# A change to a kernel

A Trainium2 kernel in raw Bass. Each change is traced through the code before it is run; then its result is given, and at the end why.

## The inputs

From the reference program:

~~~python
D_MODEL = 1024
BATCH = 1
SEQ = 256
DEPTH = 2
MIX_WIDTH = D_MODEL
HEAD_DIM = 64
ATTN_WIDTH = D_MODEL // 2
N_Q_HEADS = ATTN_WIDTH // HEAD_DIM
N_KV_HEADS = N_Q_HEADS // 4
KV_WIDTH = N_KV_HEADS * HEAD_DIM
WINDOW = 128
BLOCK = 128
ROPE_THETA = 500000.0
ROPE_DIM = HEAD_DIM // 4
CONV_WIDTH = D_MODEL // 4
CONV_K = 3
POOL_WIDTH = D_MODEL // 4
POOL_WINDOWS = (2, 4, 8, 16)
POOL_GROUP = POOL_WIDTH // len(POOL_WINDOWS)
IN_WIDTH = ATTN_WIDTH + 2 * KV_WIDTH + 3 * CONV_WIDTH + POOL_WIDTH
IN_SPLITS = (ATTN_WIDTH,
             ATTN_WIDTH + KV_WIDTH,
             ATTN_WIDTH + 2 * KV_WIDTH,
             ATTN_WIDTH + 2 * KV_WIDTH + CONV_WIDTH,
             ATTN_WIDTH + 2 * KV_WIDTH + 2 * CONV_WIDTH,
             ATTN_WIDTH + 2 * KV_WIDTH + 3 * CONV_WIDTH)
PEER_HEADS = 8
PEER_NKEYS = 128
PEER_EXPERTS = PEER_NKEYS * PEER_NKEYS
PEER_QDIM = 256
PEER_TOPK = 16
PEER_CHUNK = 128
EPS = 1e-6
MASK_VALUE = -1e30
DEPTH_2 = 1
MIX_WIDTH_2 = D_MODEL
def setup_inputs(seed=0):
    out = dict(first_inputs(seed))
    for name, value in second_inputs(seed + 1).items():
        if name != "x":
            out[name + "_2"] = value
    return out
def setup_inputs(seed=0):
    import zlib
    import numpy as np
    out = dict(_drawn_inputs(seed))
    spreads = {}
    factors = {'norm1_g': 3.465,
     'norm2_g': 3.67,
     'q_norm_g': 8.0,
     'k_norm_g': 8.0,
     'attn_sink': 8.0,
     'mix_norm_w_2': 2.824,
     's5_lambda_re_2': 64.0,
     's5_lambda_im_2': 37.752,
     's5_log_dt_2': 38.032,
     's5_b_re_2': 52.384,
     's5_b_im_2': 52.056,
     's5_c_re_2': 54.224,
     's5_c_im_2': 52.008,
     'ssd_conv_b_2': 6.32,
     'ssd_d_2': 168.807,
     'ssd_norm_w_2': 4.289,
     'xa_norm_w_2': 8.0,
     'mem_norm_w_2': 8.0,
     'ffn_norm_w_2': 4.759,
     'ffn_conv_b_2': 33.946,
     'final_norm_w_2': 21.977}
    for name, (base, spread) in spreads.items():
        noise = np.random.default_rng([zlib.crc32(name.encode()), seed]).standard_normal(out[name].shape)
        drawn = base * np.exp(spread * noise) if base else spread * noise
        out[name] = __import__('jax').numpy.asarray(drawn.astype(out[name].dtype))
    for name, factor in factors.items():
        out[name] = (out[name] * factor).astype(out[name].dtype)
    return out
~~~

## The kernel

This version passes the check below. Parts that the changes do not touch are left out, as marked.

~~~python
import math
from contextlib import ExitStack
import concourse.bass as bass
from concourse import mybir
ALU = mybir.AluOpType
ACT = mybir.ActivationFunctionType
F32 = mybir.dt.float32
F32R = mybir.dt.float32r
I32 = mybir.dt.int32
U32 = mybir.dt.uint32
AX_X = mybir.AxisListType.X
P = 128
T = 256
TT = T // P
D = 1024
KD = D // P
DEPTH = 2
EPS = 1e-6
NEG = -1e30
SLOTS = 8
HIGHS = 4
U_PARAMS, N_PARAMS = 0, 2
U_ADA, N_ADA = 2, 16
U_IN, N_IN = 18, 14
U_ADB, N_ADB = 32, 32
U_OUT, N_OUT = 64, 8
U_WQ, N_WQ = 72, 16
U_EXP, N_EXP = 88, 256
PER_LAYER = U_EXP + N_EXP
BASE2 = DEPTH * PER_LAYER
# ... lines 31 to 35 left out
UNITS = BASE2 + UNITS2
PAIRS = 64
AHEAD = 22
AHEAD_PICK = 11
L_N1, L_N2, L_BADA, L_QG, L_KG, L_CONV, L_PSC, L_SINK = 0, 8, 16, 64, 65, 66, 72, 74
L_COLS = 90
# ... lines 42 to 46 left out
W_MIX, W_XA, W_MEM, W_FFN, W_FIN = (_cols(8) for _ in range(5))
# ... lines 48 to 53 left out
C_ID, C_ONE, C_BLK, C_ROT, C_TRI, C_CAUS = (_cols(128) for _ in range(6))
# ... lines 55 to 66 stand in the diff
    def mark(self, ins, name):
# ... lines 68 to 72 left out
    def wait(self, name, value):
        self.eng.wait_ge(self.sems(name), value)
def program(nc, wstream, consts, mixconst, crow, xT, memT, pos, vec2, s5b, s5c, wglu, wdt, out):
    ctx = ExitStack()
    with ctx:
# ... lines 78 to 84 left out
        AR = sb("arena", [P, P * T])
        def rounded(at, *shape):
            return nc.alloc_sbuf_tensor_at(f"part_at_{at}", [P, *shape], F32R, offset=arena_at + 4 * at)[:, :, :]
        RING, RING_LO = two("ring", [P, SLOTS, D])
        H, H_LO = two("normed", [P, KD, T])
        WK, WK_LO = two("work", [P, 2, D])
        HOT = nc.alloc_sbuf_tensor_at("one_hots", [P, HIGHS, D], F32, offset=-(-nc.sbuf_base // 32) * 32)
        RING_HI = sb("ring_hi", [P, HIGHS, D], F32R)
        H32 = WK[:, :, :].rearrange("p a (k t) -> p (a k) t", t=T)
        STAGE = HOT[:, HIGHS - 1, :].rearrange("p (s c) -> p s c", s=2)
        H_HI = sb("normed_hi", [P, KD, T], F32R)
        X = sb("residual", [P, KD, T])
        CST = sb("consts_sb", [P, C_COLS])
        LV = sb("layer_vectors", [P, L_COLS])
        PK = sb("pool_and_keys", [P, 512])
        MOD = sb("modulation", [P, 48])
        S1G = sb("scale_gain", [P, 16])
        RS = sb("rstd", [P, 3, T])
        COSSIN = sb("rope", [P, 2, T])
# ... lines 104 to 109 stand in the diff
        pool_of = [ctx.enter_context(nc.semaphore(f"stage{i}")) for i in range(120)]
        named = {}
        def S(name):
            if name not in named:
                named[name] = pool_of[len(named)]
            return named[name]
# ... lines 116 to 132 left out
        class Arena:
            def __init__(self):
                self.at = 0
            def __call__(self, *shape, dt=F32):
# ... lines 137 to 141 left out
                v = AR[:, o:o + n]
# ... lines 143 to 149 left out
            def split(self, *shape):
                here = self.at
                full = self(*shape)
# ... lines 153 to 172 stand in the diff
            return base + (u + 1)
        class Tiles:
# ... lines 175 to 183 left out
            def linear(self, pe, base, u0, n, hi, lo, s0):
                for i in range(n):
                    b = self.bank(pe)
                    pe.wait_ge(S("split"), s0 + i + 1)
                    unit_product(pe, PS[:, b, 0:T], u0 + i, hi, lo).then_inc(units_used, 1)
        def parts_of(u):
            return RING_HI[:, u % HIGHS, :], RING_LO[:, u % SLOTS, :]
        def unit_product(pe, dst, u, hi, lo):
            w_hi, w_lo = parts_of(u)
            for k in range(KD):
                o = slice(k * P, (k + 1) * P)
                pe.matmul(dst, w_hi[:, o], hi[:, k, :], start=(k == 0), stop=False)
                pe.matmul(dst, w_hi[:, o], lo[:, k, :], start=False, stop=False)
                mm = pe.matmul(dst, w_lo[:, o], hi[:, k, :], start=False, stop=(k == KD - 1))
            return mm
        def unit_spread(pe, u, hi, lo, first, last):
            w_hi, w_lo = parts_of(u)
            for k in range(KD):
                o = slice(k * P, (k + 1) * P)
                dst = PS[:, 4 + k // 2, (k % 2) * T:(k % 2 + 1) * T]
                pe.matmul(dst, w_hi[:, o], hi, start=(first and k % 2 == 0), stop=False, skip_group_check=True)
# ... lines 205 to 207 left out
        def split_high(act, base, u, fresh):
            arrived(act.eng, base, u)
            if not fresh:
                act.eng.wait_ge(units_used, base + (u - HIGHS + 1))
            act.mark(act.eng.activation(RING_HI[:, u % HIGHS, :], RING[:, u % SLOTS, :], ACT.Copy), "high")
        def split_low(v, u, n):
            v.wait("high", n + 1)
            v.mark(v.eng.tensor_tensor(RING_LO[:, u % SLOTS, :], RING[:, u % SLOTS, :],
                                       RING_HI[:, u % HIGHS, :].bitcast(F32), ALU.subtract), "split")
        def operand_high(act, hi, full, n, ready, name):
            for k in range(n):
                act.wait(ready, k + 1)
# ... lines 220 to 272 left out
        with nc.Block() as block:
            @block.sync
            def _(sp):
                sp.dma_start(CST[:, :], consts).then_inc(S("inputs"), 16)
# ... lines 277 to 283 stand in the diff
                v.wait("inputs", 48)
# ... lines 285 to 289 left out
            def _(sc):
# ... lines 291 to 293 left out
                act(sc.activation(COSSIN[:, 1, :], red, ACT.Sin), "tables")
# ... lines 295 to 301 stand in the diff
            INV_CNT = a(2, T)
            Z = a(14, T)
            SQ = a(KD, T)
            QSQ, QVAR, QN, QR, QT = (a(5, T) for _ in range(5))
# ... lines 306 to 311 left out
            PU, P2, P4, P8, P16 = (a(2, T + 16) for _ in range(5))
            PL = a(2, T)
            MIX, MIX_LO, MIX_HI = a.split(8, T)
# ... lines 315 to 323 stand in the diff
                    pool.memset(CU, 0.0).then_inc(S("cleared"), 1)
                    pool.memset(PU, 0.0).then_inc(S("cleared"), 1)
                @block.tensor
                def _(pe):
                    pe.wait_ge(units_used, base + N_PARAMS)
# ... lines 329 to 335 stand in the diff
                        pe.matmul(PS[:, b, 0:T], blk64, QSQ[:, i, :], start=True, stop=True)\
# ... lines 337 to 347 left out
                    for hh in range(8):
                        j, half = hh // 2, hh % 2
# ... lines 350 to 362 left out
                    for hh in range(8):
                        b = tiles.bank(pe)
                        for kt in range(TT):
                            for qt in range(TT):
                                mm = pe.transpose(PS[:, b, kt * T + qt * P:kt * T + (qt + 1) * P],
                                                  SC[:, 2 * hh + qt, kt * P:(kt + 1) * P], ident)
# ... lines 369 to 378 left out
                        mm.then_inc(S("attended"), 1)
# ... lines 380 to 386 stand in the diff
                    arrived(sc, base, 0)
                    sc.activation(LV[:, :], RING[:, 0, 0:L_COLS], ACT.Copy).then_inc(units_used, 1)
                    arrived(sc, base, 1)
# ... lines 390 to 407 stand in the diff
                    act(sc.activation(QVAR, QVAR, ACT.Sqrt), "qk_rstd")
                    act.wait("maxes", 2)
                    act(sc.activation(ESK, ESK, ACT.Exp), "sink_exp")
                    for i in range(16):
# ... lines 412 to 418 stand in the diff
                    for j in range(4):
# ... lines 420 to 452 stand in the diff
                    for i in range(5):
                        v.wait("qk_sums", i + 1)
# ... lines 455 to 468 stand in the diff
                          "bank_emptied")
# ... lines 470 to 473 left out
                    vt = PS[:, b, 0:T].rearrange("p (k h d) -> p k h d", k=2, h=2)
# ... lines 475 to 481 stand in the diff
                                                   PS[:, nxt(), :], 0.125, MASK, ALU.mult, ALU.add), "bank_emptied")
                    v(dve.tensor_reduce(MX, SC, AX_X, ALU.max), "max")
                    v(dve.tensor_tensor(MX, MX, LV[:, L_SINK:L_SINK + 16], ALU.max), "max")
                    v(dve.tensor_scalar(NMX, MX, -1.0, None, ALU.mult), "maxes")
                    v(dve.tensor_tensor(ESK, LV[:, L_SINK:L_SINK + 16], MX, ALU.subtract), "maxes")
                    v(dve.tensor_tensor(CU[:, :, 1:T + 1], Z[:, 10:12, :], Z[:, 6:8, :], ALU.mult), "conv")
                    for i in range(2):
                        w = [LV[:, L_CONV + 2 * n + i:L_CONV + 2 * n + i + 1] for n in range(3)]
# ... lines 490 to 505 left out
                    for i in range(2):
# ... lines 507 to 529 stand in the diff
                    v.wait("mix_high", 1)
                    v.mark(dve.tensor_tensor(MIX_LO[:, 4:8, :], MIX[:, 4:8, :], MIX_HI[:, 4:8, :].bitcast(F32),
                                             ALU.subtract), "mix_low")
                    for j in range(4):
                        v.wait("mix_high", j + 2)
                        v.mark(dve.tensor_tensor(MIX_LO[:, j, :], MIX[:, j, :], MIX_HI[:, j, :].bitcast(F32),
# ... lines 536 to 543 stand in the diff
            end_of_block()
# ... lines 545 to 560 left out
            G = AR[:, :].rearrange("p (i t) -> p i t", i=P)
            HOTS, GROUPS = HIGHS - 1, T // 4
            hot = HOT[:, 0:HOTS, :].rearrange("p s (m t i) -> p s m t i", m=2, t=4)
            def ahead_by(g):
                return 2 * KD * (AHEAD - AHEAD_PICK) * (g + 1) // GROUPS
# ... lines 566 to 577 stand in the diff
                    for q in range(2):
                        sp.wait_ge(S(f"spilled{q}"), 16 * (AHEAD // 2))
                @block.tensor
                def _(pe):
# ... lines 582 to 593 left out
                    for h in range(8):
# ... lines 595 to 601 stand in the diff
                    tiles.n = 0
                    def ahead():
                        for p in range(AHEAD):
# ... lines 605 to 611 stand in the diff
                                                   RING[:, u % SLOTS, k * P:(k + 1) * P], H32[:, k, :],
                                                   start=(k == 0), stop=(k == KD - 1))
                                    if k == KD - 1:
                                        mm.then_inc(units_used, 1)
                                    yield
                    first = ahead()
                    for _ in range(2 * KD * AHEAD_PICK):
                        next(first)
# ... lines 620 to 625 left out
                    for g in range(GROUPS):
# ... lines 627 to 633 left out
                        for _ in range(ahead_by(g) - (ahead_by(g - 1) if g else 0)):
                            next(first)
                    for _ in first:
                        pass
                @block.scalar
                def _(sc):
                    act = Steps(sc, S)
# ... lines 641 to 647 stand in the diff
                        act.wait("key_scored", h + 1)
# ... lines 649 to 664 stand in the diff
                    def by_tile(i, src):
# ... lines 666 to 691 left out
                    while p < AHEAD:
# ... lines 693 to 695 left out
                    act.wait("ahead_gelu", AHEAD)
                @block.gpsimd
                def _(pool):
# ... lines 699 to 704 left out
                def _(dve):
# ... lines 706 to 712 stand in the diff
                        for half in range(2):
# ... lines 714 to 722 left out
                            v.wait("top", v.n["top"])
# ... lines 724 to 730 stand in the diff
                    v.wait("keys_copied", 8)
# ... lines 732 to 763 left out
# ... lines 764 to 769 stand in the diff
                        if p >= 3:
                            sp.wait_ge(S("weighted"), p - 2)
# ... lines 772 to 782 stand in the diff
                        for e in range(2):
                            pe.wait_ge(S("split"), r * SLOTS + (i + e + 1 - V0))
                            unit_product(pe, PS[:, bank, e * T:(e + 1) * T], i + e, H_HI, H_LO)\
                                .then_inc(units_used, 1)
                    def second_product(i, r, s, j, first=False, last=False):
                        pe.wait_ge(S("gated"), j + 1)
                        for e in range(2):
                            pe.wait_ge(S("split"), r * SLOTS + (i + e + 1 - V0))
                            o = slice(e * T, (e + 1) * T)
                            unit_spread(pe, i + e, E_HI[:, s, o], E_LO[:, s, o], first and e == 0, last and e == 1)\
                                .then_inc(units_used, 1)
                    def step(r, q, gelu=True):
                        j = r * 2 + q
                        if gelu:
                            pe.wait_ge(S("gelu_done"), j - AHEAD)
                        first_product(2 + 4 * q, r, 1 - q)
                        second_product(4 + 4 * q, r, q, j)
                    for p in range(AHEAD - 1):
                        second_product(V0 + 2 * p, 0, p % 2, p, first=(p == 0))
                    step(AHEAD // 2 - 1, 1, False)
                    step(AHEAD // 2, 0, False)
                    step(AHEAD // 2, 1)
                    with pe.Fori(AHEAD // 2 + 1, 31) as r:
                        step(r, 0)
                        step(r, 1)
                    step(31, 0)
                    second_product(6, 31, 1, 63, last=True)
# ... lines 810 to 817 stand in the diff
                        sc.wait_ge(S("weighted"), j + 1)
                        sc.activation(E_HI[:, s, :], E[:, s, :], ACT.Copy).then_inc(S("e_high"), 1)
# ... lines 820 to 826 stand in the diff
                        e_high(j, q)
                        high(5 + i, r)
                    for p in range(AHEAD - 1):
                        high(V0 + 2 * p, 0)
                        high(V0 + 2 * p + 1, 0)
                        e_high(p, p % 2)
                    high(4 * AHEAD - 2, 0)
                    high(4 * AHEAD - 1, 0)
                    high(4 * AHEAD, 0)
                    e_high(AHEAD - 1, 1)
                    high(4 * AHEAD + 1, 0)
                    with sc.Fori(AHEAD // 2, 31) as r:
                        step(r, 0)
# ... lines 840 to 846 stand in the diff
                @block.vector
                def _(dve):
                    def low(i, r):
                        dve.wait_ge(S("high"), r * SLOTS + (i + 1 - V0))
                        dve.tensor_tensor(RING_LO[:, i % SLOTS, :], RING[:, i % SLOTS, :],
                                          RING_HI[:, i % HIGHS, :].bitcast(F32), ALU.subtract).then_inc(S("split"), 1)
# ... lines 853 to 859 stand in the diff
                    def weight(j, s):
                        dve.wait_ge(S("gelu_done"), j + 1 - AHEAD)
                        dve.tensor_tensor(E[:, s, :], E[:, s, :],
                                          G[:, bass.ds(j * 2, 2), :].rearrange("p a b -> p (a b)"), ALU.mult)\
                            .then_inc(S("weighted"), 1)
                    def rest(j, s):
# ... lines 866 to 871 stand in the diff
                        weight(j, q)
                        low(3 + i, r)
                        low(4 + i, r)
                        rest(j, q)
                        low(5 + i, r)
                    for p in range(AHEAD - 1):
                        low(V0 + 2 * p, 0)
# ... lines 879 to 906 stand in the diff
# ... lines 907 to 916 left out
        MIX = a(8, T)
# ... lines 918 to 932 left out
        C8 = [a(8) for _ in range(16)]
# ... lines 934 to 939 left out
        HF = AR[:, m_at:m_at + KD * T].rearrange("p (k t) -> p k t", k=KD)
        MIX_HI2 = rounded(seg_at, 8, T)
        MIX_LO = rounded(mix_at, 8, T)
        with nc.Block() as block:
            @block.sync
            def _(sp):
                stream(sp, base, SLOTS, V_XQ + SLOTS)
            @block.gpsimd
            def _(pool):
# ... lines 949 to 951 left out
            def _(pe):
# ... lines 953 to 971 left out
                for j, after in enumerate(S5_AFTER):
                    tiles.linear(pe, base, V_IN + i, after - i, H_HI, H_LO, i)
                    i = after
                    pe.wait_ge(S("bank_emptied"), 1 + j // 4)
                    s5_input(j)
                tiles.linear(pe, base, V_IN + i, N_IN2 - i, H_HI, H_LO, i)
# ... lines 978 to 1039 left out
                tiles.linear(pe, base, V_OUT, 8, MIX_HI2, MIX_LO, N_IN2)
            @block.scalar
            def _(sc):
# ... lines 1043 to 1053 left out
                for i in range(HIGHS):
                    split_high(act, base, V_IN + i, True)
                operand_high(act, H_HI, H, KD, "m_applied", "h_high")
# ... lines 1057 to 1059 left out
                for i in range(N_IN2):
                    sc.wait_ge(units_used, used(base, V_IN + i))
                    dst = ZU[:, i, :] if i < 8 else XP[:, i - 8, 3:3 + T]
                    act.mark(sc.activation(dst, PS[:, nxt(), 0:T], ACT.Copy), "bank_emptied")
                    split_high(act, base, V_IN + i + HIGHS, False)
# ... lines 1065 to 1080 left out
                for i in range(14):
                    act.wait("convolved", i + 1)
                    act.mark(sc.activation(XC[:, i, :], XC[:, i, :], ACT.Silu,
# ... lines 1084 to 1101 left out
            def _(dve):
# ... lines 1103 to 1289 left out
                for i in range(8):
                    if i + HIGHS < 8:
                        split_low(v, V_OUT + i + HIGHS, N_IN2 + i + HIGHS)
                    dve.wait_ge(units_used, used(base, V_OUT + i))
# ... lines 1294 to 1307 left out
        with nc.Block() as block:
            @block.sync
            def _(sp):
                sp.dma_start(MEM, memT).then_inc(S("mem"), 16)
                stream(sp, base, V_XQ + SLOTS, V_FFN + SLOTS)
            @block.tensor
            def _(pe):
# ... lines 1315 to 1323 left out
                for k in range(KD):
# ... lines 1325 to 1333 left out
                    mm.then_inc(units_used, 1)
# ... lines 1335 to 1361 left out
            def _(sc):
# ... lines 1363 to 1373 left out
                for i in range(16):
                    sc.wait_ge(units_used, used(base, V_XQ + i))
# ... lines 1376 to 1380 left out
                sc.wait_ge(units_used, used(base, V_XV + 7))
# ... lines 1382 to 1396 left out
            def _(dve):
# ... lines 1398 to 1429 left out
                for i in range(8):
                    if i + HIGHS < 8:
                        split_low(v, V_XO + i + HIGHS, 24 + i + HIGHS)
                    dve.wait_ge(units_used, used(base, V_XO + i))
# ... lines 1434 to 1442 left out
        with nc.Block() as block:
            @block.sync
            def _(sp):
                stream(sp, base, V_FFN + SLOTS, UNITS2)
                sp.wait_ge(S("final_applied"), KD)
                sp.dma_start(out, H[:, :, :]).then_inc(S("stored"), 16)
                sp.wait_ge(S("stored"), 16)
            @block.gpsimd
            def _(pool):
                pool.memset(GP, 0.0).then_inc(S("cleared"), 1)
            @block.tensor
            def _(pe):
# ... lines 1455 to 1457 left out
                def up(f, u):
                    if f >= 2:
                        pe.wait_ge(S("hidden"), f - 1)
                    for n in range(2):
                        pe.wait_ge(S("split"), u + n - V_FFN + 1)
                        unit_product(pe, PS[:, 2 + f % 2, n * T:(n + 1) * T], u + n, H_HI, H_LO)\
                            .then_inc(units_used, 1)
                    return u + 2
                def down(f, u):
                    pe.wait_ge(S("hidden_low"), f + 1)
                    pe.wait_ge(S("split"), u - V_FFN + 1)
                    unit_spread(pe, u, F_HI[:, f % 2, :], F_LO[:, f % 2, :], f == 0, f == N_FF - 1)\
                        .then_inc(units_used, 1)
# ... lines 1471 to 1479 left out
            def _(sc):
# ... lines 1481 to 1487 left out
                for f in range(N_FF):
                    sc.wait_ge(units_used, used(base, V_FFN + (1 if f == 0 else 3 * f)))
# ... lines 1490 to 1506 left out
            def _(dve):
# ... lines 1508 to 1513 left out
                for f in range(N_FF):
# ... lines 1515 to 1524 left out
                    if f >= 2:
                        dve.wait_ge(units_used, used(base, V_FFN + 3 * (f - 2) + 4))
# ... lines 1527 to 1535 left out
                dve.wait_ge(units_used, used(base, UNITS2 - 1))
# ... lines 1537 to 1570 left out
def kernel(**inputs):
# ... lines 1572 to 1583 left out
    for l in range(DEPTH):
# ... lines 1585 to 1600 left out
        ada = g["w_ada"][l].T.reshape(N_ADA + N_ADB, P, D)
# ... lines 1602 to 1675 left out
~~~

## The check

Each version is built for the chip and then run in the instruction-level simulator with its race detector on. The run must end, and the outputs must be finite and agree with the reference within bounds. A version can fail by a data race, a semaphore race, a deadlock, NaN or inf, wrong values, a read of memory that it has not written, or a refusal by the build. The simulator fills memory that was never written with NaN and refuses most reads of bytes that still belong to an earlier tile.

## Change 1, to the kernel above

~~~diff
--- before.py
+++ after.py
@@ -55,12 +55,34 @@
 C_IOTA, C_I16, C_INV = _cols(128), _cols(16), _cols(1)
 C_COLS = _at
 C_MASK, C_CNT = 0, 512
+HOISTED = 8
+HOIST_AT = 14
 def expert_unit(i):
     if i < 2 * AHEAD:
         return i if i < 2 else 2 * i - 2 - i % 2
     if i < 4 * AHEAD - 2:
         return 4 * ((i - 2 * AHEAD) // 2) + 4 + i % 2
     return i
+def layer_stream(layer):
+    first = layer * PER_LAYER
+    parts = [("params", U_PARAMS, N_PARAMS), ("ada", U_ADA, N_ADA), ("in", U_IN, N_IN),
+             ("adb", U_ADB, N_ADB - HOISTED), ("out", U_OUT, N_OUT), ("wq", U_WQ, N_WQ)]
+    units, place = [], {}
+    for name, u, n in parts:
+        place[name] = len(units)
+        if layer == 0 or name not in ("ada", "adb"):
+            units += range(first + u, first + u + n)
+    place["exp"] = len(units)
+    units += [first + U_EXP + expert_unit(i) for i in range(N_EXP)]
+    return units, place
+def hoisted_units(layer):
+    own = [(layer * PER_LAYER + U_ADB + i, 16 + i) for i in range(N_ADB - HOISTED, N_ADB)]
+    after = (layer + 1) * PER_LAYER
+    rest = [(after + U_ADA + i, i) for i in range(N_ADA)] + [(after + U_ADB + i, 16 + i) for i in range(N_ADB - HOISTED)]
+    return own + rest if layer + 1 < DEPTH else own
+PLACES = [layer_stream(layer) for layer in range(DEPTH)]
+STREAM = [u for units, _ in PLACES for u in units] + list(range(BASE2, UNITS))
+STARTS = [sum(len(units) for units, _ in PLACES[:n]) for n in range(DEPTH + 1)]
 class Steps:
     def __init__(self, eng, sems):
         self.eng, self.sems, self.n = eng, sems, {}
@@ -104,6 +126,7 @@
         J = sb("routes", [P, 3, T])
         PS = ctx.enter_context(nc.psum_tensor("banks", [P, 8, 512], F32))
         SPILL = nc.dram_tensor("spill", (DEPTH, AHEAD, P, 512), F32, kind="Internal").ap()
+        CROW_KEPT = nc.dram_tensor("c_row_kept", (P, D), F32, kind="Internal").ap()
         RAW = [PK[:, 0:512], RS[:, 0:2, :].rearrange("p a t -> p (a t)"), J[:, 0:2, :].rearrange("p a t -> p (a t)")]
         loaded = [ctx.enter_context(nc.semaphore(f"loaded{i}")) for i in range(SLOTS)]
         units_used = ctx.enter_context(nc.semaphore("units_used"))
@@ -153,20 +176,9 @@
                 self.at = here
                 return full, self(*shape, dt=F32R), self(*shape, dt=F32R)
         def stream(sp, base, u0, u1):
-            def one(u, s):
-                sp.wait_ge(units_used, u - (SLOTS - 1))
-                sp.dma_start(RING[:, s, :], wstream[u]).then_inc(loaded[s], 16)
-            n = (u1 - u0) // SLOTS
-            if n > 1:
-                with sp.Fori(0, n) as r:
-                    for s in range(SLOTS):
-                        one(r * SLOTS + (base + u0 + s), (u0 + s) % SLOTS)
-                u0 += n * SLOTS
-            for u in range(u0, u1):
-                one(base + u, u % SLOTS)
-        def stream_experts(sp, base, i):
-            sp.wait_ge(units_used, base + U_EXP + i - (SLOTS - 1))
-            sp.dma_start(RING[:, i % SLOTS, :], wstream[base + U_EXP + expert_unit(i)]).then_inc(loaded[i % SLOTS], 16)
+            for n in range(base + u0, base + u1):
+                sp.wait_ge(units_used, n - (SLOTS - 1))
+                sp.dma_start(RING[:, n % SLOTS, :], wstream[STREAM[n]]).then_inc(loaded[n % SLOTS], 16)
         def arrived(eng, base, u):
             eng.wait_ge(loaded[u % SLOTS], base * (16 // SLOTS) + 16 * (u // SLOTS + 1))
         def used(base, u):
@@ -277,7 +289,7 @@
                 sp.dma_start(X[:, :, :], xT).then_inc(S("inputs"), 16)
                 sp.dma_start(posi, pos).then_inc(S("inputs"), 16)
                 for u in range(SLOTS):
-                    sp.dma_start(RING[:, u, :], wstream[u]).then_inc(loaded[u], 16)
+                    sp.dma_start(RING[:, u, :], wstream[STREAM[u]]).then_inc(loaded[u], 16)
             @block.vector
             def _(dve):
                 v = Steps(dve, S)
@@ -295,7 +307,10 @@
         end_of_block()
         at = {}
         for layer in range(DEPTH):
-            base = layer * PER_LAYER
+            base = STARTS[layer]
+            place = PLACES[layer][1]
+            S_ADA, S_IN, S_ADB, S_OUT, S_WQ, S_EXP = (place[n] for n in ("ada", "in", "adb", "out", "wq", "exp"))
+            S_END = S_EXP + N_EXP
             a = Arena()
             CROW = a(D)
             MASK = a(512)
@@ -315,9 +330,16 @@
             with nc.Block() as block:
                 @block.sync
                 def _(sp):
-                    sp.dma_start(CROW, crow).then_inc(S("c_row"), 16)
+                    if layer == 0:
+                        sp.dma_start(CROW, crow).then_inc(S("c_row"), 16)
                     sp.dma_start(AR[:, D:2 * D], mixconst).then_inc(S("mix_consts"), 16)
-                    stream(sp, base, SLOTS, U_WQ + SLOTS)
+                    if layer == 0:
+                        stream(sp, base, SLOTS, S_IN)
+                        sp.wait_ge(S("c_act"), 1)
+                        sp.dma_start(CROW_KEPT, CROW).then_inc(S("c_row_kept"), 16)
+                    stream(sp, base, max(SLOTS, S_IN if layer == 0 else 0), S_WQ + SLOTS)
+                    if layer == 0:
+                        sp.wait_ge(S("c_row_kept"), 16)
                 @block.gpsimd
                 def _(pool):
                     pool.memset(VP, 0.0).then_inc(S("cleared"), 1)
@@ -329,7 +351,7 @@
                     norm_sum(pe, SQ, KD, "n1")
                     pe.wait_ge(S("h_low"), KD)
                     tiles = Tiles()
-                    tiles.linear(pe, base, U_IN, N_IN, H_HI, H_LO, 0)
+                    tiles.linear(pe, base, S_IN, N_IN, H_HI, H_LO, 0)
                     pe.wait_ge(S("qk_squares"), 1)
                     for i in range(5):
                         b = tiles.bank(pe)
@@ -380,7 +402,7 @@
                     pe.wait_ge(S("conv_mixed"), 2)
                     pe.wait_ge(S("bank_emptied"), tiles.n)
                     pe.wait_ge(S("mix_low"), 5)
-                    tiles.linear(pe, base, U_OUT, N_OUT, MIX_HI, MIX_LO, N_IN)
+                    tiles.linear(pe, base, S_OUT, N_OUT, MIX_HI, MIX_LO, N_IN)
                 @block.scalar
                 def _(sc):
                     act = Steps(sc, S)
@@ -390,18 +412,19 @@
                     sc.activation(PK[:, :], RING[:, 1, 0:512], ACT.Copy).then_inc(units_used, 1)
                     norm_squares(act, X[:, :, :], SQ, "n1")
                     norm_root(act, "n1")
-                    act.wait("c_row", 16)
-                    act(sc.activation(CROW, CROW, ACT.Silu), "c_act")
+                    if layer == 0:
+                        act.wait("c_row", 16)
+                        act(sc.activation(CROW, CROW, ACT.Silu), "c_act")
                     for i in range(HIGHS):
-                        split_high(act, base, U_IN + i, True)
+                        split_high(act, base, S_IN + i, True)
                     operand_high(act, H_HI, H, KD, "n1_applied", "h_high")
                     nxt = Drain(sc)
                     for i in range(N_IN):
-                        sc.wait_ge(units_used, used(base, U_IN + i))
+                        sc.wait_ge(units_used, used(base, S_IN + i))
                         b = nxt()
                         act.mark(sc.activation(Z[:, i, :], PS[:, b, 0:T], ACT.Copy), "bank_emptied")
                         if i + HIGHS < N_IN:
-                            split_high(act, base, U_IN + i + HIGHS, False)
+                            split_high(act, base, S_IN + i + HIGHS, False)
                     act.wait("bank_emptied", N_IN)
                     act(sc.activation(QSQ, Z[:, 0:5, :], ACT.Square), "qk_squares")
                     act.wait("qk_inverse", 1)
@@ -412,7 +435,7 @@
                         act.mark(sc.activation(SC[:, i, :], SC[:, i, :], ACT.Exp, bias=NMX[:, i:i + 1],
                                                accum_out=SUM[:, i:i + 1]), "exps")
                     for i in range(HIGHS):
-                        split_high(act, base, U_OUT + i, False)
+                        split_high(act, base, S_OUT + i, False)
                     act.wait("conv_mixed", 2)
                     act.wait("bank_emptied", at["pool"])
                     act.mark(sc.activation(MIX_HI[:, 4:8, :], MIX[:, 4:8, :], ACT.Copy), "mix_high")
@@ -420,33 +443,38 @@
                         act.wait("bank_emptied", at["attended"] + j + 1)
                         act.mark(sc.activation(MIX_HI[:, j, :], MIX[:, j, :], ACT.Copy), "mix_high")
                     for i in range(HIGHS, N_OUT):
-                        split_high(act, base, U_OUT + i, False)
+                        split_high(act, base, S_OUT + i, False)
                 @block.vector
                 def _(dve):
                     v = Steps(dve, S)
                     dve.wait_ge(units_used, base + N_PARAMS)
                     norm_inverse(v, D, "n1")
-                    v.wait("c_act", 1)
+                    if layer == 0:
+                        v.wait("c_act", 1)
                     def modulation(u0, n, c):
-                        for i in range(n):
+                        for i in range(n if layer == 0 else 0):
                             u = u0 + i
                             arrived(dve, base, u)
                             dve.tensor_tensor_reduce(RING[:, u % SLOTS, :], RING[:, u % SLOTS, :], CROW, 1.0, 0.0,
                                                      ALU.mult, ALU.add, MOD[:, c + i:c + i + 1])\
                                 .then_inc(units_used, 1)
-                    modulation(U_ADA, N_ADA, 0)
-                    dve.wait_ge(units_used, used(base, U_ADA + N_ADA - 1))
-                    v(dve.tensor_tensor(MOD[:, 0:16], MOD[:, 0:16], LV[:, L_BADA:L_BADA + 16], ALU.add), "mod")
+                    modulation(S_ADA, N_ADA, 0)
+                    ready = 16
+                    if layer == 0:
+                        dve.wait_ge(units_used, used(base, S_ADA + N_ADA - 1))
+                    else:
+                        ready = 40
+                    v(dve.tensor_tensor(MOD[:, 0:ready], MOD[:, 0:ready], LV[:, L_BADA:L_BADA + ready], ALU.add), "mod")
                     v(dve.tensor_scalar(S1G[:, 0:8], MOD[:, 8:16], 1.0, None, ALU.add), "mod")
                     v(dve.tensor_tensor(S1G[:, 0:8], S1G[:, 0:8], LV[:, L_N1:L_N1 + 8], ALU.mult), "mod")
                     for i in range(HIGHS):
-                        split_low(v, U_IN + i, i)
+                        split_low(v, S_IN + i, i)
                     norm_apply(v, H[:, :, :], X[:, :, :], S1G[:, 0:8], MOD[:, 0:8], "n1")
                     operand_low(v, H_LO, H, H_HI, KD, "h_high", "h_low")
                     for i in range(HIGHS, N_IN):
-                        split_low(v, U_IN + i, i)
-                    dve.wait_ge(units_used, used(base, U_IN + N_IN - 1))
-                    modulation(U_ADB, 3, 16)
+                        split_low(v, S_IN + i, i)
+                    dve.wait_ge(units_used, used(base, S_IN + N_IN - 1))
+                    modulation(S_ADB, 3, 16)
                     nxt = Drain(dve)
                     nxt.n = N_IN
                     v.n["bank_emptied"] = N_IN
@@ -455,14 +483,14 @@
                         v(dve.tensor_scalar(QVAR[:, i, :], PS[:, nxt(), 0:T], 1.0 / 64, EPS, ALU.mult, ALU.add),
                           "bank_emptied")
                     v(dve.reciprocal(QVAR, QVAR), "qk_inverse")
-                    modulation(U_ADB + 3, 2, 19)
+                    modulation(S_ADB + 3, 2, 19)
                     v.wait("qk_rstd", 1)
                     v(dve.scalar_tensor_tensor(QN[:, 0:4, :], Z[:, 0:4, :], LV[:, L_QG:L_QG + 1], QVAR[:, 0:4, :],
                                                ALU.mult, ALU.mult), "qk_normed")
                     v(dve.scalar_tensor_tensor(QN[:, 4, :], Z[:, 4, :], LV[:, L_KG:L_KG + 1], QVAR[:, 4, :],
                                                ALU.mult, ALU.mult), "qk_normed")
                     v(dve.tensor_tensor(QR, QN, COSSIN[:, 0:1, :].to_broadcast([P, 5, T]), ALU.mult), "qk_cos")
-                    modulation(U_ADB + 5, 1, 21)
+                    modulation(S_ADB + 5, 1, 21)
                     for i in range(5):
                         v.wait("qk_rotated", i + 1)
                         v(dve.tensor_tensor(QT[:, i, :], PS[:, nxt(), 0:T], COSSIN[:, 1, :], ALU.mult),
@@ -475,7 +503,7 @@
                     v(dve.tensor_copy(VP[:, :, 0, 0:64], vt[:, :, 0, :]), "v_padded")
                     v(dve.tensor_copy(VP[:, :, 1, 64:128], vt[:, :, 1, :]), "bank_emptied")
                     v.wait("mix_consts", 16)
-                    modulation(U_ADB + 6, 2, 22)
+                    modulation(S_ADB + 6, 2, 22)
                     for hh in range(8):
                         v.wait("scored", hh + 1)
                         v(dve.scalar_tensor_tensor(SC[:, 2 * hh:2 * hh + 2, :].rearrange("p a b -> p (a b)"),
@@ -507,23 +535,24 @@
                         v.wait("pool_mixed", i + 1)
                         v(dve.tensor_scalar(MIX[:, 6 + i, :], PS[:, nxt(), 0:T], LV[:, L_PSC + i:L_PSC + i + 1],
                                             None, ALU.mult), "bank_emptied")
-                    modulation(U_ADB + 8, 16, 24)
+                    modulation(S_ADB + 8, 16, 24)
                     v.wait("exps", 16)
                     v.wait("sink_exp", 1)
                     v(dve.tensor_tensor(SUM, SUM, ESK, ALU.add), "soft")
                     v(dve.reciprocal(SUM, SUM), "soft")
                     v(dve.tensor_tensor(SC, SC, SUM.unsqueeze(2).to_broadcast([P, 16, T]), ALU.mult), "probs")
                     for hh in range(8):
-                        modulation(U_ADB + 24 + hh, 1, 40 + hh)
                         v.wait("probs_turned", hh + 1)
                         v(dve.tensor_copy(PT[:, hh, :, :].rearrange("p a b -> p (a b)"), PS[:, nxt(), :]),
                           "bank_emptied")
-                    dve.wait_ge(units_used, used(base, U_ADB + N_ADB - 1))
-                    v(dve.tensor_tensor(MOD[:, 16:48], MOD[:, 16:48], LV[:, L_BADA + 16:L_BADA + 48], ALU.add), "mod")
+                    if layer == 0:
+                        dve.wait_ge(units_used, used(base, S_ADB + N_ADB - HOISTED - 1))
+                        v(dve.tensor_tensor(MOD[:, 16:40], MOD[:, 16:40], LV[:, L_BADA + 16:L_BADA + 40], ALU.add),
+                          "mod")
                     v(dve.tensor_scalar(S1G[:, 8:16], MOD[:, 32:40], 1.0, None, ALU.add), "mod")
                     v(dve.tensor_tensor(S1G[:, 8:16], S1G[:, 8:16], LV[:, L_N2:L_N2 + 8], ALU.mult), "mod")
                     for i in range(HIGHS):
-                        split_low(v, U_OUT + i, N_IN + i)
+                        split_low(v, S_OUT + i, N_IN + i)
                     for j in range(4):
                         v.wait("attended", j + 1)
                         v(dve.tensor_copy(MIX[:, j, :], PS[:, nxt(), 0:T]), "bank_emptied")
@@ -536,8 +565,8 @@
                                                  ALU.subtract), "mix_low")
                     for i in range(N_OUT):
                         if i + HIGHS < N_OUT:
-                            split_low(v, U_OUT + i + HIGHS, N_IN + i + HIGHS)
-                        dve.wait_ge(units_used, used(base, U_OUT + i))
+                            split_low(v, S_OUT + i + HIGHS, N_IN + i + HIGHS)
+                        dve.wait_ge(units_used, used(base, S_OUT + i))
                         v.mark(dve.scalar_tensor_tensor(X[:, i, :], PS[:, nxt(), 0:T], col(MOD[:, 16:24], i),
                                                         X[:, i, :], ALU.mult, ALU.add), "bank_emptied")
                     v.wait("bank_emptied", nxt.n)
@@ -566,12 +595,12 @@
             with nc.Block() as block:
                 @block.sync
                 def _(sp):
-                    stream(sp, base, U_WQ + SLOTS, U_EXP)
+                    stream(sp, base, S_WQ + SLOTS, S_EXP)
                     def spill(p):
                         sp.wait_ge(S("ahead_gelu"), p + 1)
                         sp.dma_start(SPILL[layer, p], STAGE[:, p % 2, :]).then_inc(S(f"spilled{p % 2}"), 16)
                     for i in range(2 * AHEAD + SLOTS):
-                        stream_experts(sp, base, i)
+                        stream(sp, base, S_EXP + i, S_EXP + i + 1)
                         if i >= SLOTS + 3 and i % 2:
                             spill((i - SLOTS - 3) // 2)
                     spill(AHEAD - 1)
@@ -595,7 +624,7 @@
                         for i in (2 * h, 2 * h + 1):
                             b = tiles.bank_after(pe, "q_copied")
                             pe.wait_ge(S("split"), i + 1)
-                            unit_product(pe, PS[:, b, 0:T], U_WQ + i, H_HI, H_LO).then_inc(units_used, 1)
+                            unit_product(pe, PS[:, b, 0:T], S_WQ + i, H_HI, H_LO).then_inc(units_used, 1)
                         if h >= 1:
                             keys(h - 1)
                     keys(7)
@@ -605,7 +634,7 @@
                             if p >= 2:
                                 pe.wait_ge(S("ahead_gelu"), p - 1)
                             for e in range(2):
-                                u = U_EXP + 2 * p + e
+                                u = S_EXP + 2 * p + e
                                 arrived(pe, base, u)
                                 for k in range(KD):
                                     mm = pe.matmul(PS[:, 6 + p % 2, e * T:(e + 1) * T],
@@ -641,7 +670,7 @@
                     norm_squares(act, X[:, :, :], SQ, "n2")
                     norm_root(act, "n2")
                     for i in range(HIGHS):
-                        split_high(act, base, U_WQ + i, True)
+                        split_high(act, base, S_WQ + i, True)
                     operand_high(act, H_HI, H32, KD, "n2_applied", "h_high")
                     nxt = Drain(sc)
                     def keys(h):
@@ -649,16 +678,16 @@
                         act.mark(sc.activation(KS[:, 4 * h:4 * h + 4, :].rearrange("p a b -> p (a b)"),
                                                PS[:, h % 2, :], ACT.Copy), "keys_copied")
                     for i in range(N_WQ):
-                        sc.wait_ge(units_used, used(base, U_WQ + i))
+                        sc.wait_ge(units_used, used(base, S_WQ + i))
                         act.mark(sc.activation(Q[:, i, :], PS[:, nxt(), 0:T], ACT.Copy), "q_copied")
                         if i + HIGHS < N_WQ:
-                            split_high(act, base, U_WQ + i + HIGHS, False)
+                            split_high(act, base, S_WQ + i + HIGHS, False)
                         if i % 2 and i >= 3:
                             keys(i // 2 - 1)
                     keys(7)
                     nxt.n = 0
                     def ahead_gelu(p):
-                        sc.wait_ge(units_used, used(base, U_EXP + 2 * p + 1))
+                        sc.wait_ge(units_used, used(base, S_EXP + 2 * p + 1))
                         if p >= 2:
                             sc.wait_ge(S(f"spilled{p % 2}"), 16 * (p // 2))
                         act.mark(sc.activation(STAGE[:, p % 2, :], PS[:, 6 + p % 2, :], ACT.Gelu), "ahead_gelu")
@@ -706,7 +735,7 @@
                     v = Steps(dve, S)
                     norm_inverse(v, D, "n2")
                     for i in range(HIGHS):
-                        split_low(v, U_WQ + i, i)
+                        split_low(v, S_WQ + i, i)
                     norm_apply(v, H32, X[:, :, :], S1G[:, 8:16], MOD[:, 24:32], "n2")
                     operand_low(v, H_LO, H32, H_HI, KD, "h_high", "h_low")
                     def top16(rows, src, val, idx):
@@ -724,7 +753,7 @@
                     for h in range(8):
                         for i in (2 * h, 2 * h + 1):
                             if i + HIGHS < N_WQ:
-                                split_low(v, U_WQ + i + HIGHS, i + HIGHS)
+                                split_low(v, S_WQ + i + HIGHS, i + HIGHS)
                         if h >= 1:
                             v.wait("keys_copied", h)
                             top16(range(4 * h - 4, 4 * h), lambda r: KS[:, r, :], V16, I16)
@@ -764,6 +793,9 @@
             with nc.Block() as block:
                 E, E_LO, E_HI = WK[:, :, 0:512], WK_LO[:, :, 0:512], WK_LO[:, :, 512:1024]
                 V0 = 2 * AHEAD
+                CROWX = AR[:, 0:D]
+                ADAX = [AR[:, D * (b + 1):D * (b + 2)] for b in range(4)]
+                hoisted = hoisted_units(layer)
                 @block.sync
                 def _(sp):
                     def reload(p):
@@ -772,11 +804,26 @@
                         sp.dma_start(RAW[p % 3], SPILL[layer, p]).then_inc(S(f"reloaded{p % 3}"), 16)
                     for p in range(3):
                         reload(p)
-                    for i in range(V0 + SLOTS, 4 * AHEAD + 2):
-                        stream_experts(sp, base, i)
-                        if i > V0 + SLOTS and i % 2:
-                            reload((i - V0 - SLOTS - 1) // 2 + 3)
-                    stream(sp, base, U_EXP + 4 * AHEAD + 2, PER_LAYER + SLOTS)
+                    def hoist(k):
+                        if k == 0:
+                            sp.wait_ge(S("weighted"), 10)
+                            sp.dma_start(CROWX, CROW_KEPT).then_inc(S("c_row"), 16)
+                        if 0 <= k < len(hoisted):
+                            if k >= 4:
+                                sp.wait_ge(S("hoisted"), k - 3)
+                            sp.dma_start(ADAX[k % 4], wstream[hoisted[k][0]]).then_inc(S(f"ada{k % 4}"), 16)
+                    k = 0
+                    for i in range(V0 + SLOTS, N_EXP + SLOTS):
+                        stream(sp, base, S_EXP + i, S_EXP + i + 1)
+                        if i < 4 * AHEAD + 2:
+                            if i > V0 + SLOTS and i % 2:
+                                reload((i - V0 - SLOTS - 1) // 2 + 3)
+                                if i > V0 + SLOTS + 20:
+                                    hoist(k)
+                                    k += 1
+                        elif i % 4 == 1:
+                            hoist(k)
+                            k += 1
                 @block.tensor
                 def _(pe):
                     def first_product(i, r, bank):
@@ -810,8 +857,8 @@
                 @block.scalar
                 def _(sc):
                     def high(i, r):
-                        sc.wait_ge(loaded[i % SLOTS], (base + U_EXP) * 2 + 16 * (i // SLOTS + 1) + 16 * r)
-                        sc.wait_ge(units_used, base + r * SLOTS + (U_EXP + i - HIGHS + 1))
+                        sc.wait_ge(loaded[i % SLOTS], (base + S_EXP) * 2 + 16 * (i // SLOTS + 1) + 16 * r)
+                        sc.wait_ge(units_used, base + r * SLOTS + (S_EXP + i - HIGHS + 1))
                         sc.activation(RING_HI[:, i % HIGHS, :], RING[:, i % SLOTS, :], ACT.Copy)\
                             .then_inc(S("high"), 1)
                     def e_high(j, s):
@@ -820,7 +867,7 @@
                     def step(r, q):
                         j, i = r * 2 + q, 4 * q
                         high(2 + i, r)
-                        sc.wait_ge(units_used, base + U_EXP + r * SLOTS + i)
+                        sc.wait_ge(units_used, base + S_EXP + r * SLOTS + i)
                         sc.activation(E[:, q, :], PS[:, q, :], ACT.Gelu).then_inc(S("gelu_done"), 1)
                         high(3 + i, r)
                         high(4 + i, r)
@@ -840,7 +887,7 @@
                         step(r, 1)
                     step(31, 0)
                     high(6, 31)
-                    sc.wait_ge(units_used, base + U_EXP + 252)
+                    sc.wait_ge(units_used, base + S_EXP + 252)
                     sc.activation(E[:, 1, :], PS[:, 1, :], ACT.Gelu).then_inc(S("gelu_done"), 1)
                     high(7, 31)
                     e_high(63, 1)
@@ -853,7 +900,7 @@
                     def weight_ahead(p):
                         dve.wait_ge(S(f"reloaded{p % 3}"), 16 * (p // 3 + 1))
                         if p >= 2:
-                            dve.wait_ge(units_used, used(base, U_EXP + V0 + 2 * (p - 2) + 1))
+                            dve.wait_ge(units_used, used(base, S_EXP + V0 + 2 * (p - 2) + 1))
                         dve.tensor_tensor(E[:, p % 2, :], RAW[p % 3],
                                           G[:, 2 * p:2 * p + 2, :].rearrange("p a b -> p (a b)"), ALU.mult)\
                             .then_inc(S("weighted"), 1)
@@ -866,6 +913,16 @@
                         dve.wait_ge(S("e_high"), j + 1)
                         dve.tensor_tensor(E_LO[:, s, :], E[:, s, :], E_HI[:, s, :].bitcast(F32), ALU.subtract)\
                             .then_inc(S("gated"), 1)
+                    def modulate(p):
+                        k = p - HOIST_AT
+                        if not 0 <= k < len(hoisted):
+                            return
+                        if k == 0:
+                            dve.wait_ge(S("c_row"), 16)
+                        c = hoisted[k][1]
+                        dve.wait_ge(S(f"ada{k % 4}"), 16 * (k // 4 + 1))
+                        dve.tensor_tensor_reduce(ADAX[k % 4], ADAX[k % 4], CROWX, 1.0, 0.0, ALU.mult, ALU.add,
+                                                 MOD[:, c:c + 1]).then_inc(S("hoisted"), 1)
                     def step(r, q):
                         j, i = r * 2 + q, 4 * q
                         low(2 + i, r)
@@ -879,28 +936,35 @@
                         low(V0 + 2 * p + 1, 0)
                         weight_ahead(p)
                         rest(p, p % 2)
+                        modulate(p)
                     low(4 * AHEAD - 2, 0)
                     weight_ahead(AHEAD - 1)
                     low(4 * AHEAD - 1, 0)
                     low(4 * AHEAD, 0)
                     rest(AHEAD - 1, 1)
                     low(4 * AHEAD + 1, 0)
-                    with dve.Fori(AHEAD // 2, 31) as r:
-                        step(r, 0)
-                        step(r, 1)
+                    modulate(AHEAD - 1)
+                    for r in range(AHEAD // 2, 31):
+                        for q in range(2):
+                            step(r, q)
+                            modulate(2 * r + q)
                     step(31, 0)
+                    dve.wait_ge(S("hoisted"), len(hoisted))
+                    dve.tensor_tensor(MOD[:, 40:48], MOD[:, 40:48], LV[:, L_BADA + 40:L_BADA + 48], ALU.add)\
+                        .then_inc(S("gate2"), 1)
+                    dve.wait_ge(S("gate2"), 1)
                     low(6, 31)
                     weight(63, 1)
                     low(7, 31)
                     rest(63, 1)
-                    dve.wait_ge(units_used, base + PER_LAYER)
+                    dve.wait_ge(units_used, base + S_END)
                     for k in range(KD):
                         i = dve.scalar_tensor_tensor(X[:, k, :], PS[:, 4 + k // 2, (k % 2) * T:(k % 2 + 1) * T],
                                                      MOD[:, 40 + k:41 + k], X[:, k, :], ALU.mult, ALU.add)
                     i.then_inc(S("x_done"), 1)
                     dve.wait_ge(S("x_done"), 1)
             end_of_block()
-        base = BASE2
+        base = STARTS[DEPTH]
         a = Arena()
         V2 = a(W_COLS)
         SB = a(2, 8, P)
~~~

### Trace

1. Inventory, in diff order.
- Constants: `layer_stream`, `hoisted_units`, `PLACES`, `STREAM`, `STARTS` give a compact stream order over an unchanged `wstream`.
- `CROW_KEPT`: new DRAM tensor (P, D).
- `stream`: unrolled, indexed by `STREAM[n]`, slot `n % SLOTS`; `stream_experts` is gone.
- Preload: `STREAM[u]`. `base` becomes `STARTS[layer]`, with `S_*` places.
- Mixer sync: `c_row` load, `CROW_KEPT` store and semaphore `c_row_kept`, for layer 0 only.
- Mixer scalar and vector: Silu and modulation only in layer 0; 24 adb units instead of 32; bias widths 16/40.
- Query block: renamed places.
- Expert block: `CROWX`, `ADAX` over `AR`; semaphores `c_row`, `ada0..3`, `hoisted`, `gate2`; MOD columns; the vector `Fori` is unrolled.
- Second half: `base = STARTS[DEPTH]`.

2. Places. Layer 0: params 0, ada 2, in 18, adb 32 (24 units), out 56, wq 64, exp 80, end 336. Layer 1: params 0, ada 2 (empty), in 2, adb 16 (empty), out 16, wq 24, exp 40, end 296. `STARTS` is 0, 336, 632. Does `base * (16 // SLOTS) + 16 * (u // SLOTS + 1)` still hold? It needs a base divisible by 8: 336 = 42·8, 632 = 79·8. `high` uses `(base + S_EXP) * 2` and slot `i % SLOTS`: 80 and 376 are both multiples of 8. The slot arithmetic agrees everywhere printed.

3. Are all units streamed exactly once? Layer 0: preload 0..7, then 8..17, then 18..71, the query block 72..79 and 80..131 (52 experts), then i = 52..263, reaching 343 = 336+7. Layer 1 starts at its own 8, runs to 31, then 32..39, experts 40..91, then to 303, which is global 639 = 632+7. The second half starts at `SLOTS`. Its last index is 632+UNITS2−1, the last element of `STREAM`. Expert order: the old tail used the identity from i = 90, and `expert_unit` returns i from 86, so the contents agree. Unit n waits for n−7 uses, so unit n−8 has been released.

4. Counts on `units_used`. Layer 0: scalar 2, vector 16, PE 14, vector 24 after `used(base, S_IN + N_IN - 1)`, then PE out. The first out product needs "split", and its `split_low` follows `dve.wait_ge(units_used, used(base, S_ADB + N_ADB - HOISTED - 1))`, value 56. Layer 1: scalar 2, PE waits for base+2, then PE only. Could increments from two engines mix there? No vector increment exists with `range(n if layer == 0 else 0)`.

5. Split buffers. Layer 1 out unit 16 waits for base+13, so unit 12, the previous owner of high slot 0, is done; unit 17 waits for 14, and so on. The fresh splits of units 2..5 begin after the block end. Low slot 0 for unit 16 last held unit 8, also done. Can the scalar engine stall at `split_high(act, base, S_OUT + i, False)` in layer 0? It needs 53..56 uses; `modulation(S_ADB + 8, 16, 24)` stands before `v.wait("exps", 16)`, so the adb units do not depend on that stall.

6. Modulation columns in layer 0: 3+2+1+2+16 = 24 units into columns 16..39. The bias goes to 0:16, then to 16:40 after the count of 56. S1G's 32:40 and the 24:32 used later are inside. Columns 40..47 are read only at the end of the expert block.

7. `CROW_KEPT`. Sync streams to 17 first; unit 17 needs 10 uses, so vector ada work, so `c_act`, so `c_row`, which is issued first. No cycle. The store waits `c_act` 1, after Silu completes, so the activated row is kept. Nothing printed rewrites CROW in the block, and the vector engine only reads it. `sp.wait_ge(S("c_row_kept"), 16)` ends the sync program, so the later DRAM read sees landed data; the Trainium skill's DMA page demands exactly this full count.

8. Overlay on G. G rows are 256 words. CROWX takes rows 0..3, ADAX[0] rows 4..7, ADAX[3] rows 16..19. `weight_ahead(p)` reads rows 2p, 2p+1, so rows 0..19 are read by p = 0..9. `sp.wait_ge(S("weighted"), 10)` precedes every hoist DMA on the same program. Later readers start at row 20. Are the buffers overwritten while in use? For k ≥ 4 sync waits hoisted k−3, meaning tile k−4 has finished its read and in-place write. Each buffer has its own semaphore; the vector wait is 16·(k//4+1), for k = 47 192, its twelfth load.

9. Hoist trips on sync. V0 = 44. Odd i from 73 to 89 give k = 0..8. Then i%4==1 from 93 gives k = 9 + (i−93)/4; k = 47 falls at i = 245, and the last is k = 51 at 261. Layer 0 has 8+16+24 = 48 entries, all issued; layer 1 has 8. Vector calls: p = 0..20, 21, then j = 22..61; k = p−14 reaches 47 exactly at 61. So `wait_ge(S("hoisted"), len(hoisted))` can be met, at 48 and at 8.

10. Deadlock in the ahead part. At i = 81, k = 4 waits hoisted 1. Streaming unit 81 already required units through 73 used, hence gated 15, hence `rest(14)` done; next on vector is `modulate(14)`, whose loads were issued at i = 73. In general hoist k needs `modulate(k+10)`, whose units 64+2k, 65+2k are already used. In reverse, `modulate(p)` needs i = 45+2p, which needs units to 37+2p, product p−4, and reload p−1, which waits weighted p−3. Both are behind the vector position.

11. Deadlock in the steady part. Hoist k is at i = 57+4k, needing units through 49+4k used and `modulate(k+10)`. That step's lows end at unit 4k+45, already used, so vector is at the modulate or past it, and its data went out earlier. In reverse, `modulate(j)` needs the hoist at i = 4j+1, which needs units to 4j−7, second product j−3 at most. Vector has passed it. First trip j = 22: k = 8, i = 89. Last j = 61: i = 245, needing units to 237, product 58. No cycle.

12. Values. Own entries write columns 40..47 from U_ADB+24..31; the rest write the next layer's 0..15 from ada and 16..39 from adb. Does overwriting 0..39 in layer 0's expert block spoil anything? Its printed MOD readers take only columns 40..47. Layer 1 adds bias to 0:40 once, with its own LV after `units_used` base+2. The 40:48 bias uses LV columns 56..63, still this layer's. `gate2` is awaited before the final read. The skill's Vector page warns that same-engine read-after-write needs a semaphore; `hoisted` and `gate2` supply both.

13. Operands. `tensor_tensor_reduce` keeps the old form, fp32 SBUF, full partitions. With integer r, `bass.ds(j * 2, 2)` has already been used through `step(31, 0)`. The DRAM tensor adds no SBUF. Seven new semaphore names come from a pool of 120; the naming reset in `end_of_block` is left out, but "split" counts restart in every block, which fits a reset.

14. Weighing. No fault was found. The riskiest access is the hoist DMA onto G's rows, closed by `sp.wait_ge(S("weighted"), 10)` and, on reuse, by `sp.wait_ge(S("hoisted"), k - 3)`. Residual risk lies in left-out lines that may use old unit offsets. The forecast is that the version will pass.

Verdict before the run: it passes the check (chance of passing: 88 in 100).

### Result

The version passed the check. It also gave the right result on a Trainium2 chip.

## Why change 1 passed

A near version deadlocked:

~~~text
DeadlockException: Deadlock detected!
simulate(): machine quiescent with 53 timeline(s) still parked — deadlock:
  core 0 I-4128: parked on SemWait { wait: SyncWait { sync_type: semaphore, id: 118, ant_name: Some("stage9"), wait_mode: sem_ge_imm, wait_value: Some(10), wait_reg: None }, receive_overhead_ns: 0 }
  core 0 I-5798: parked on SemWait { wait: SyncWait { sync_type: semaphore, id: 120, ant_name: Some("stage11"), wait_mode: sem_ge_imm, wait_value: Some(51), wait_reg: None }, receive_overhead_ns: 29 }
~~~

From that version to this one:

~~~diff
--- before.py
+++ after.py
@@ -57,5 +57,5 @@
 C_MASK, C_CNT = 0, 512
 HOISTED = 8
-HOIST_AT = 13
+HOIST_AT = 14
 def expert_unit(i):
     if i < 2 * AHEAD:
@@ -813,4 +813,5 @@
                                 sp.wait_ge(S("hoisted"), k - 3)
                             sp.dma_start(ADAX[k % 4], wstream[hoisted[k][0]]).then_inc(S(f"ada{k % 4}"), 16)
+                    k = 0
                     for i in range(V0 + SLOTS, N_EXP + SLOTS):
                         stream(sp, base, S_EXP + i, S_EXP + i + 1)
@@ -818,7 +819,10 @@
                             if i > V0 + SLOTS and i % 2:
                                 reload((i - V0 - SLOTS - 1) // 2 + 3)
-                                hoist((i - V0 - SLOTS - 1) // 2 - HOIST_AT + 3)
+                                if i > V0 + SLOTS + 20:
+                                    hoist(k)
+                                    k += 1
                         elif i % 4 == 1:
-                            hoist((i - SLOTS - 1) // 4 - HOIST_AT + 3)
+                            hoist(k)
+                            k += 1
                 @block.tensor
                 def _(pe):
~~~

The easiest place to break is the handoff between the two halves of the sync loop. `hoist(k)` must issue every index once, in order, because `modulate` waits `16 * (k // 4 + 1)` on each buffer. With `k = 0` and `k += 1`, i = 73..89 (odd) gives 0..8 and i = 93 gives 9. Index 47 goes out at i = 245, and `HOIST_AT = 14` has the vector engine consume it at j = 61.

The near version computed the index. At i = 89, `(i - V0 - SLOTS - 1) // 2 - HOIST_AT + 3` is 8. At i = 93, `(i - SLOTS - 1) // 4 - HOIST_AT + 3` is 11, so tiles 9 and 10 were never loaded. In layer 0 the vector engine reaches `modulate(22)`, k = 9, and waits for 48 on `ada1`, which has 32. `hoisted` stays at 9. Sync passes k = 11 and 12, then at k = 13 needs 10: likely I-4128. The splits had reached unit 93, which is 50. The tensor engine's `first_product` for unit 94 waits for 88 + 7 - 44 = 51: likely I-5798. The message prints stage names only, but both values match. The rule is in the code: each wait needs its own earlier load.

The trace in hindsight. The forecast was right. Step 9 decided it: it enumerated both index sequences and found k = 9 following 8, with all 48 entries issued, which is exactly what the near version loses. Steps 10 and 11 then showed in both directions that the producer and consumer positions close no cycle; there is a small exception in their counts. Step 11 says that the lows before `modulate(k+10)` end at unit 4k+45; for k = 9 that call is `modulate(19)` in the ahead part, whose lows end at unit 83, not 81. Unit 83 is still within the units through 85 already used at i = 93, so the conclusion stands. The final ranking put the overlay on `G` first, whereas the near run points at index continuity; step 8's closure of the overlay still stands. Step 13 inferred the semaphore naming reset from left-out lines, and step 14 left open whether left-out lines use old unit offsets. The pass settles both for the simulator, and the correct chip result is consistent with it.

To carry over. When one engine's loop issues numbered loads from two branches with different strides and another engine consumes every number, list the indices on both sides of the branch change and compare the full sequence with the consumer's waits.
